# A change to a kernel

A Trainium2 kernel in Tile for eight cores. Each change is traced through the code before it is run; then its result is given, and at the end why.

## The inputs

From the reference program:

~~~python
D_MODEL = 1024
BATCH = 1
SEQ = 256
DEPTH = 1
DEC_BATCH = 1
DEC_SEQ = 2048
PAST_LEN = 256
GRID_W = 64
CONV_DIM = 512
CONV_WIDTH = 31
N_HEADS = 8
QK_NOPE = 64
QK_ROPE = 32
V_DIM = 64
Q_LORA = 256
KV_LORA = 128
N_EXPERTS = 16
EXPERT_FF = 512
EC_FACTOR = 2
ROPE_BASE = 10000.0
Q_BLOCK = 128
EPS = 1e-6
IN_SIZES = (2 * CONV_DIM, Q_LORA, KV_LORA, QK_ROPE, 2 * D_MODEL)
IN_COLS = sum(IN_SIZES)
IN_SPLITS = tuple(int(s) for s in np.cumsum(IN_SIZES)[:-1])
kernel_name = 'hybrid_conformer_mla_ec_moe_diffusion_step'
~~~

The reference program's inputs, by name, type and shape, before any split over the cores:

~~~text
x_prompt: bfloat16 [1, 256, 1024]
x_sample: bfloat16 [1, 2048, 1024]
cache_ckv: bfloat16 [1, 1, 256, 128]
cache_kpe: bfloat16 [1, 1, 256, 32]
c: bfloat16 [1, 1024]
c_ctx: bfloat16 [1024]
w_ada: bfloat16 [1, 1024, 6144]
b_ada: bfloat16 [1, 6144]
norm1: bfloat16 [1, 1024]
w_in: bfloat16 [1, 1024, 3488]
conv_dw: bfloat16 [1, 31, 512]
conv_dw_b: bfloat16 [1, 512]
conv_ln_g: bfloat16 [1, 512]
conv_ln_b: bfloat16 [1, 512]
w_conv_out: bfloat16 [1, 512, 1024]
q_norm: bfloat16 [1, 256]
w_qb: bfloat16 [1, 256, 768]
kv_norm: bfloat16 [1, 128]
w_kvb: bfloat16 [1, 128, 1024]
w_o_mla: bfloat16 [1, 512, 1024]
w_out: bfloat16 [1, 1024, 1024]
norm2: bfloat16 [1, 1024]
w_router: bfloat16 [1, 1024, 16]
w_e_gate: bfloat16 [1, 16, 1024, 512]
w_e_up: bfloat16 [1, 16, 1024, 512]
w_e_down: bfloat16 [1, 16, 512, 1024]
final_norm: bfloat16 [1024]
~~~

## The kernel

This version passes the check below. Parts that the changes do not touch are left out, as marked.

~~~python
import numpy as np
import ml_dtypes
import concourse.bass as bass
from concourse.libnrt import PhysicalAddress
from concourse.replica_groups import get_dma_mask_from_physical, logical_to_physical_core_id
from concourse import mybir
F32 = mybir.dt.float32
F32R = mybir.dt.float32r
F16 = mybir.dt.float16
BF16 = mybir.dt.bfloat16
I32 = mybir.dt.int32
U32 = mybir.dt.uint32
AF = mybir.ActivationFunctionType
OP = mybir.AluOpType
AX = mybir.AxisListType
ALL = ("core_a", "core_b", "hbm")
GROUPS = [list(range(8))]
EPS = 1e-6
def input_shard_spec():
    return {
        "w_ada": (None, None, ALL),
        "b_ada": (None, ALL),
        "w_qb": (None, None, ALL),
        "w_kvb": (None, None, ALL),
        "w_e_gate": (None, ALL, None, None),
        "w_e_up": (None, ALL, None, None),
        "w_e_down": (None, ALL, None, None),
    }
def _tables():
    n, half = 2048, 16
    rows = n // 64
    r = np.repeat(np.arange(rows), 64).astype(np.float32)
    c = np.tile(np.arange(64), rows).astype(np.float32)
    fr = (10000.0 ** (-np.arange(0, half, 2, dtype=np.float32) / half)).astype(np.float32)
    ar, ac = r[:, None] * fr, c[:, None] * fr
    cos = np.concatenate([np.cos(ar), np.cos(ar), np.cos(ac), np.cos(ac)], 1).astype(np.float32)
    sin = np.concatenate([-np.sin(ar), np.sin(ar), -np.sin(ac), np.sin(ac)], 1).astype(np.float32)
    tok = np.concatenate([cos, sin], 1)
    return tok, np.ascontiguousarray(tok.T)
def kernel(tc, ins, outs, dbg=None):
    nc = tc.nc
    P = 128
    tok_np, feat_np = _tables()
    bf = ml_dtypes.bfloat16
    c_tok = nc.inline_tensor(tok_np, name="c_tok")
    c_feat = nc.inline_tensor(feat_np, name="c_feat")
    c_id32 = nc.inline_tensor(np.eye(128, dtype=np.float32), name="c_id32")
    c_id16 = nc.inline_tensor(np.eye(128, dtype=np.float16), name="c_id16")
    c_idbf = nc.inline_tensor(np.eye(128).astype(bf), name="c_idbf")
    msk = np.ones((8, 128, 2), np.float32)
    msk[0, :, 0] = 0.0
    msk[7, :, 1] = 0.0
    c_msk = nc.inline_tensor(msk, name="c_msk")
    tri = np.triu(np.ones((128, 128)), 1).astype(bf)
    ones_ = np.ones((128, 128)).astype(bf)
    blk = np.kron(np.eye(2), np.ones((64, 64))).astype(bf)
    c_tri = nc.inline_tensor(np.concatenate([tri, ones_, blk], 1), name="c_tri")
    sel = np.zeros((128, 2, 128), np.float32)
    sel[0, 0, :] = 1.0
    sel[64, 1, :] = 1.0
    c_sel = nc.inline_tensor(sel.reshape(128, 256), name="c_sel")
    bsel = np.zeros((6, 130), np.float32)
    for a in range(2):
        bsel[3 * a:3 * a + 3, 64 * a:64 * a + 64] = 1.0
        bsel[3 * a:3 * a + 3, 128 + a] = 1.0
    c_bsel = nc.inline_tensor(bsel.astype(bf), name="c_bsel")
    NR = 4
    pst = np.zeros((128, NR), np.int32)
    for i in range(NR):
        pst[:, i] = (np.arange(128) % 64 + 1) << (24 - 6 * i)
    c_pst = nc.inline_tensor(pst, name="c_pst")
    caps = np.tile(np.array([256.0, 32.0], np.float32), (128, 1))
    c_caps = nc.inline_tensor(caps, name="c_caps")
    row = np.zeros((128, 18), np.int64)
    for ch in range(16):
        row[:, ch] = (ch % 2) * 1024 + (ch // 2) * 128 + np.arange(128)
    for ch in range(2):
        row[:, 16 + ch] = ch * 128 + np.arange(128)
    pay = np.stack([row // 64, row % 64], -1).astype(np.float16)
    c_pay = nc.inline_tensor(pay.reshape(128, 36), name="c_pay")
    x_s, x_p = ins["x_sample"], ins["x_prompt"]
    pid = nc.partition_id()
    pid_sp = nc.sync.partition_id()
    left = (pid + 7) % 8
    right = (pid + 1) % 8
    import contextlib
    es = contextlib.ExitStack()
    with es:
        const = es.enter_context(tc.tile_pool(name="const", bufs=1))
        dram = es.enter_context(tc.tile_pool(name="dram", bufs=1, space=bass.MemoryType.DRAM))
        ps = es.enter_context(tc.tile_pool(name="ps", bufs=4, space=bass.MemoryType.PSUM))
        wk = es.enter_context(tc.tile_pool(name="wk", bufs=2))
        arena = es.enter_context(tc.tile_pool(name="arena", bufs=1))
        def A(shape, dt, off, name):
            return arena.tile(shape, dt, name=name, offset=off)
        R2, R3, R4, R5, R6, R7, R8, R9, R10 = 55808, 88064, 103936, 112128, 122304, 135456, 144672, 149792, 157984
        def mmt(shape=None, dt=F32):
            return ps.tile(shape or [P, 512], dt, tag="mm", bufs=4, name="mmt")
        def dump(name, ap, eng=None):
            if dbg is not None and name in dbg:
                (eng or nc.sync).dma_start(dbg[name], ap)
        V, S, G, T = nc.vector, nc.scalar, nc.gpsimd, nc.tensor
        id32 = const.tile([P, P], F32, name="id32")
        id16 = const.tile([P, P], F16, name="id16")
        idbf = const.tile([P, P], BF16, name="idbf")
        vrows = const.tile([64, P], BF16, name="vrows")
        V.memset(vrows[:], 0.0)
        xt = A([P, 3, 1024], BF16, R2, "xt")
        wada = A([P, 8, 768], BF16, R2 + 29568, "wada")
        winA = A([P, 8, 1440], BF16, 0, "winA")
        winG = A([P, 8, 2048], BF16, 23040, "winG")
# ... lines 112 to 114 left out
        nc.sync.dma_start(vrows[8:16, :], ins["c_ctx"][:].rearrange("(k p) -> k p", p=P))
        nc.scalar.dma_start(idbf[:], c_idbf[:, :])
        nc.sync.dma_start(vrows[16:24, :], ins["norm1"][0, :].rearrange("(k p) -> k p", p=P))
        nc.scalar.dma_start(vrows[24:30, :], ins["b_ada"][0, :].rearrange("(k p) -> k p", p=P))
# ... lines 119 to 122 left out
        dwr = const.tile([31, 512], BF16, name="dwr")
        nc.gpsimd.dma_start(dwr[:], ins["conv_dw"][0])
        for k in range(0, 8, 2):
            (nc.sync if k % 4 == 0 else nc.scalar).dma_start(wada[:, k:k + 2, :], wsrc[:, k:k + 2, :])
        nc.sync.dma_start(xt[0:128, 1, :], x_s[0, bass.ds(pid * 256 + 66, 128), :])
        nc.sync.dma_start(xt[62:128, 0, :], x_s[0, bass.ds(pid * 256, 66), :])
        nc.sync.dma_start(xt[0:62, 2, :], x_s[0, bass.ds(pid * 256 + 194, 62), :])
        nc.sync.dma_start(xt[30:62, 0, :], x_p[0, bass.ds(pid * 32, 32), :])
        nc.sync.dma_start(xt[0:15, 0, :], x_p[0, bass.ds(left * 32 + 17, 15), :])
        nc.sync.dma_start(xt[15:30, 0, :], x_p[0, bass.ds(right * 32, 15), :])
# ... lines 133 to 137 left out
        qkg = const.tile([P, 384], BF16, name="qkg")
        nc.sync.dma_start(qkg[:, 0:256], ins["q_norm"][0:1, :].broadcast_to([P, 256]))
        nc.sync.dma_start(qkg[:, 256:384], ins["kv_norm"][0:1, :].broadcast_to([P, 128]))
        rtok = const.tile([P, 3, 64], F32, name="rtok")
        nc.sync.dma_start(rtok[:, 1:3, :], c_tok[bass.ds(pid * 256, 256), :].rearrange("(a p) f -> p a f", p=P))
        V.memset(rtok[:, 0, 0:32], 1.0)
        V.memset(rtok[:, 0, 32:64], 0.0)
        mask = const.tile([P, 2], F32, name="mask")
        nc.sync.dma_start(mask[:], c_msk[bass.ds(pid, 1), :, :].rearrange("o p t -> (o p) t"))
        wkv = const.tile([P, 128], BF16, name="wkv")
        nc.sync.dma_start(wkv[:], ins["w_kvb"][0])
        wqr = const.tile([P, 2, 96], BF16, name="wqr")
        nc.sync.dma_start(wqr[:], ins["w_qb"][0].rearrange("(k p) c -> p k c", p=P))
        cck = const.tile([P, 2, 128], BF16, name="cck")
        nc.sync.dma_start(cck[:], ins["cache_ckv"][0, 0].rearrange("(a p) f -> p a f", p=P))
        ckp = const.tile([P, 2, 32], BF16, name="ckp")
        nc.sync.dma_start(ckp[:], ins["cache_kpe"][0, 0].rearrange("(a p) f -> p a f", p=P))
        for h in range(2):
            nc.sync.dma_start(winA[:, :, 512 - 512 * h:1024 - 512 * h], wisrc[:, :, 512 - 512 * h:1024 - 512 * h])
        rfeat = A([P, 2048], F32, R9, "rfeat")
        nc.sync.dma_start(rfeat[64:128, :], c_feat[:, :])
        wco = A([P, 4, 1024], BF16, R4, "wco")
        for q4 in range(4):
            c0 = 1440 + q4 * 512
# ... lines 162 to 164 left out
        partS = dram.tile([2048, 1024], BF16, name="partS")
        partP = dram.tile([256, 1024], BF16, name="partP")
        zt = const.tile([P, 512], BF16, name="zt")
        V.memset(zt[:], 0.0)
        nc.sync.dma_start(partS[:].rearrange("(p a) (b d) -> p (a b) d", p=P, b=2), zt[:].unsqueeze(1).to_broadcast([P, 32, 512]))
        nc.sync.dma_start(partP[:].rearrange("(p a) (b d) -> p (a b) d", p=P, b=2), zt[:].unsqueeze(1).to_broadcast([P, 4, 512]))
        onesh = const.tile([P, P], F16, name="onesh")
        V.memset(onesh[:], 1.0 / 512)
        onesb = const.tile([P, P], BF16, name="onesb")
        V.memset(onesb[:], 1.0 / 512)
        epst = const.tile([P, 1], F32, name="epst")
        V.memset(epst[:], EPS)
        negh = const.tile([P, 4], F32, name="negh")
        V.memset(negh[:], -0.5)
        pv = mmt([P, 512], BF16)
        T.transpose(pv[:, 0:64], vrows[:], idbf[0:64, 0:64])
        vc = const.tile([P, 64], F32, name="vc")
        V.tensor_copy(vc[:], pv[:, 0:64])
        sg = wk.tile([P, 16], F32, name="sg")
        S.activation(sg[:], vc[:, 0:16], AF.Tanh, scale=0.5)
        sl = wk.tile([P, 16], F32, name="sl")
        V.scalar_tensor_tensor(sl[:], sg[:], 1.0, vc[:, 0:16], OP.add, OP.mult)
        V.tensor_scalar(sl[:], sl[:], 0.5, None, OP.mult)
        st = const.tile([P, 8, 4], F16, name="st")
# ... lines 189 to 195 left out
        mtmp = wk.tile([P, 6, 4], F32, name="mtmp")
        V.tensor_copy(mtmp[:].rearrange("p a b -> p (a b)"), pm[:, 0:24])
        mloc = const.tile([P, 6, 2], F32, name="mloc")
        V.tensor_tensor(mloc[:], mtmp[:, :, 0:2], mtmp[:, :, 2:4], OP.add)
        V.tensor_tensor(mloc[:], mloc[:], vc[:, 24:30].unsqueeze(2).to_broadcast([P, 6, 2]), OP.add)
        mall = const.tile([P, 8, 12], F32, name="mall")
        with tc.collective(replica_groups=GROUPS, shared_outs=[mall[:]], sems=1) as cc:
            (recv,) = cc.sems
            inc = cc.remote_dma_broadcast_einops(mall[:], mloc[:].rearrange("p a b -> p (a b)"), remote_sem=recv, repeat="R p f -> S p R f")
            cc.wait_inc(recv, inc, acquire=[mall[:]])
        ss = const.tile([P, 4], F32, name="ss")
        V.memset(ss[:], 1.0)
        rs = const.tile([P, 4], F32, name="rs")
        xT = A([P, 8, 348], F32, R2 + 18432, "xT")
        xs = [None] * 3
        for t in (1, 0, 2):
            n = 128 if t < 2 else 92
            junk = wk.tile([P, 1024], BF16, name="junk", bufs=1)
            S.activation(junk[0:n, :], xt[0:n, t, :], AF.Square, accum_out=ss[0:n, t:t + 1])
        G.tensor_scalar(rs[:], ss[:], 1.0 / 1024, EPS, OP.mult, OP.add)
        G.tensor_tensor(rs[:], rs[:], negh[:], OP.pow)
        for t in (1, 0, 2):
            n = 128 if t < 2 else 92
            xs[t] = A([P, 1024], F32, R2 + 6144 + t * 4096, f"xs{t}")
            V.tensor_scalar(xs[t][0:n, :], xt[0:n, t, :], rs[0:n, t:t + 1], None, OP.mult)
        for k in range(8):
            px = mmt()
            for t in range(3):
                n = 128 if t < 2 else 92
                T.transpose(px[:, t * 128:t * 128 + n], xs[t][0:n, k * 128:(k + 1) * 128], id32[0:n, 0:n])
            (S.copy if k % 2 else V.tensor_copy)(xT[:, k, :], px[:, 0:348])
        mv = mall[:].rearrange("p r (j w) -> p (r j) w", w=2)
        a1 = const.tile([P, 8, 2], F32, name="a1")
# ... lines 229 to 232 left out
        for k in range(8):
            htmp = wk.tile([P, 288], F32, name="htmp")
            for (a, b, w) in ((0, 62, 1), (62, 348, 0)):
                V.tensor_scalar(hh[:, k, a:b], xT[:, k, a:b], a1[:, k, w:w + 1], sh1[:, k, w:w + 1], OP.mult, OP.add)
            for (a, b, w) in ((30, 62, 1), (62, 318, 0)):
                S.activation(htmp[:, a - 30:b - 30], xT[:, k, a:b], AF.Identity, bias=sh1[:, k, w:w + 1], scale=a1[:, k, w:w + 1])
            G.tensor_tensor(hl[:, k, :], htmp[:], hh[:, k, 30:318], OP.subtract)
        for (a, m) in ((0, 0), (15, 1), (318, 0), (333, 1)):
# ... lines 241 to 243 left out
        TT = ((0, 32), (32, 128), (160, 128))
        kvout = const.tile([32, 160], BF16, name="kvout")
        qs = const.tile([P, 6], F32, name="qs")
        V.memset(qs[:], 1.0)
        qr = const.tile([P, 6], F32, name="qr")
        pqs = [ps.tile([P, 512], F32, tag=tg, bufs=2, name="pq") for tg in ("o", "o", "st")]
        for t, (o, n) in enumerate(TT):
            for k in range(8):
                T.matmul(pqs[t][0:n, 0:416], hh[:, k, 30 + o:30 + o + n], winA[:, k, 1024:1440], start=(k == 0), stop=False)
        qkvs = []
        for t, (o, n) in enumerate(TT):
# ... lines 255 to 259 left out
            junk = wk.tile([P, 1024], BF16, name="junk", bufs=1)
# ... lines 261 to 263 left out
        for t, (o, n) in enumerate(TT):
# ... lines 265 to 273 left out
            ksw = wk.tile([P, 32], F32, name="ksw")
# ... lines 275 to 294 left out
        kvd = dram.tile([32, 8, 160], BF16, name="kvd")
        with tc.collective(replica_groups=GROUPS, shared_outs=[gat[:], kvd[:]], sems=2) as cc:
            s0, s1 = cc.sems
            inc = cc.remote_dma_broadcast_einops(gat[:].rearrange("p r a b -> p r (a b)"), snd[:].rearrange("p a b -> p (a b)"), remote_sem=s0, repeat="R p f -> S p R f")
            inc2 = cc.remote_dma_broadcast_einops(kvd[:], kvout[:], remote_sem=s1, repeat="R p f -> S p R f")
            cc.wait_inc(s0, inc, acquire=[gat[:]])
            cc.wait_inc(s1, inc2, acquire=[kvd[:]])
        pdw = mmt([P, 512], BF16)
        for ch in range(4):
            T.transpose(pdw[:, ch * 32:ch * 32 + 31], dwr[:, ch * 128:(ch + 1) * 128], idbf[0:31, 0:31])
        dwT = const.tile([P, 4, 32], BF16, name="dwT")
        V.tensor_scalar(dwT[:, :, 0:31], pdw[:, 0:128].rearrange("p (a b) -> p a b", a=4)[:, :, 0:31], 0.5, None, OP.mult)
        hgb = const.tile([P, 8], F32, name="hgb")
# ... lines 308 to 316 left out
        for ch in range(4):
# ... lines 318 to 320 left out
            sgb = wk.tile([P, 348], F32, name="sgb", bufs=1)
# ... lines 322 to 327 left out
        def conv_taps():
            for ch in range(4):
                pc = ps.tile([P, 512], F32, tag="o", bufs=2, name="pc")
                for tap in range(31):
                    T.matmul(pc[:, 0:318], diags[ch][:, tap, :], vt[:, ch, tap:tap + 318], start=(tap == 0), stop=(tap == 30))
                    if tap % 4 == 3:
                        yield
                S.activation(cv[:, ch, 0:32], pc[:, 0:32], AF.Identity, bias=vc[:, 30 + ch:31 + ch])
                S.activation(cv[:, ch, 32:288], pc[:, 62:318], AF.Identity, bias=vc[:, 30 + ch:31 + ch])
                V.tensor_copy(cvh[:, ch, :], cv[:, ch, :])
                yield
# ... lines 339 to 362 left out
        mrow = const.tile([P, 2, 48], F32, name="mrow")
        V.tensor_copy(mrow[:], mv.rearrange("p g w -> p w g"))
        t2 = wk.tile([P, 2, 8], F32, name="t2")
# ... lines 366 to 371 left out
        mr = const.tile([96, P], F32, name="mr")
        V.tensor_copy(mr[:], pr[0:96, 0:128])
        mr16 = const.tile([96, P], F16, name="mr16")
        V.tensor_copy(mr16[:], pr[0:96, 0:128])
        mdram = dram.tile([2, 48, P], F32, name="mdram")
        nc.sync.dma_start(mdram[:].rearrange("w g p -> (w g) p"), mr[:])
        mdram16 = dram.tile([2, 48, P], F16, name="mdram16")
        nc.sync.dma_start(mdram16[:].rearrange("w g p -> (w g) p"), mr16[:])
        wq = const.tile([P, 2, 128], BF16, name="wq")
# ... lines 381 to 383 left out
        KA = A([97, 2560], F32R, 0, "KA")
        QA = A([97, 2304], F32R, 10240, "QA")
        ckT = A([P, 256], BF16, 19456, "ckT")
        ckP = A([P, 2, 8, 32], F16, 19968, "ckP")
        VA = A([P, 20, 128], F16, R8, "VA")
# ... lines 389 to 391 left out
        id32r = const.tile([P, P], F32R, name="id32r")
        V.tensor_copy(id32r[:], id32[:])
        one1 = const.tile([P, 1], F32, name="one1")
# ... lines 395 to 406 left out
        def cpr(h, a=0, n=256):
            return ckP[:, h, :, :].rearrange("p a b -> p (a b)")[:, a:a + n]
        QS = QA[:, 0:2048].rearrange("p (b r t) -> p r b t", b=4, r=8)
# ... lines 410 to 425 left out
        def build_q(m):
# ... lines 427 to 434 left out
            if m < 4:
                for r in range(2):
                    (S.copy if r else V.tensor_copy)(QS[0:64, 2 * m + r, :, :], pq[0:64, r * 256:r * 256 + 256].rearrange("p (b t) -> p b t", b=4))
                qm = wk.tile([P, 512], F32, name="qm", bufs=1)
# ... lines 439 to 460 left out
        def gate(j):
            pg = mmt()
            for k in range(8):
                T.matmul(pg[:, 0:288], winG[:, k, j * 128:128 + j * 128], hh[:, k, 30:318], start=(k == 0), stop=(k == 7))
            S.activation((cg if j < 8 else ga)[:, j % 8, :], pg[:, 0:288], AF.Tanh, scale=0.5)
        def wco_unit(j):
            pg = mmt()
            for k in range(4):
                T.matmul(pg[:, 0:288], wco[:, k, j * 128:(j + 1) * 128], cs[:, k, :], start=(k == 0), stop=(k == 3))
            V.scalar_tensor_tensor(cg[:, j, :], cg[:, j, :], 1.0, pg[:, 0:288], OP.add, OP.mult)
# ... lines 471 to 483 left out
        def gates():
            for j in range(16):
                gate(j)
                yield
        def wcos():
            for j in range(8):
                wco_unit(j)
                yield
        def chain(*gens):
            for g in gens:
                yield from g
        def merge(*streams):
            live = [[g, n, 0] for g, n in streams]
            while live:
                st_ = min(live, key=lambda z: z[2] / z[1])
                try:
                    next(st_[0])
                    st_[2] += 1
                except StopIteration:
                    live.remove(st_)
        def view(t_, a, t):
            o, n = TT[t]
            return t_[:, a * o:a * o + a * n].rearrange("p (a f) -> p a f", a=a)
        def pass1(b):
            tiles = range(16, 18) if b == 4 else range(4 * b, 4 * b + 4)
            keysets = [(2304, 256)] if b == 4 else [(i * 512, 512 if i < 4 else 256) for i in range(5)]
            for z in tiles:
                mx = wk.tile([P, 5], F32, name="mx", bufs=3)
# ... lines 512 to 523 left out
        def pass2(b, odst):
            chunks = range(18, 20) if b == 4 else range(18)
            n = 256 if b == 4 else 512
            po = ps.tile([P, 512], F32, tag="o", bufs=2, name="po")
            pend = []
            def pv(last):
                ch, pe, first = pend.pop(0)
                T.matmul(po[:, 0:n], VA[:, ch, :], pe[:, 0:n], start=first, stop=last)
            for i, ch in enumerate(chunks):
                pS = ps.tile([P, 512], F32, tag="st", bufs=2, name="pS")
                T.matmul(pS[:, 0:n], KA[:, ch * 128:(ch + 1) * 128], QA[:, b * 512:b * 512 + n], start=True, stop=True)
                pe = wk.tile([P, 512], F16, name="pe", bufs=4)
# ... lines 536 to 543 left out
        def epilogue(b, n, po, odst):
            nq = n // 128
            srow = wk.tile([65, 512], F32, name="srow", bufs=1)
# ... lines 547 to 551 left out
            rc4 = wk.tile([P, 4], F32, name="rc4")
            V.reciprocal(rc4[:, 0:nq], pr_[:, 0:nq])
            rrep = wk.tile([P, 4, 64], F32R, name="rrep", bufs=1)
# ... lines 555 to 559 left out
            rc = wk.tile([64, 512], F32, name="rc", bufs=1)
# ... lines 561 to 563 left out
        def exchange_o(t):
            src, dst = view(osb, 8, t), view(oal, 8, t)
            with tc.collective(replica_groups=GROUPS, shared_outs=[dst], sems=1) as cc:
                (s0,) = cc.sems
                inc = cc.remote_dma_broadcast_einops(dst, src, remote_sem=s0, rearrange="R p S f -> S p R f")
                cc.wait_inc(s0, inc, acquire=[dst])
        def tail(t):
            o, n = TT[t]
# ... lines 572 to 576 left out
            for g in range(2):
# ... lines 578 to 581 left out
                aog = wk.tile([P, 4, 128], F32, name="aog", bufs=1)
# ... lines 583 to 587 left out
            junk = wk.tile([P, 1024], BF16, name="junk", bufs=1)
            for hf in range(2):
# ... lines 590 to 594 left out
                V.tensor_tensor(x2[0:n, t, c], x2[0:n, t, c], xm[0:n, t, c], OP.add)
                S.activation(junk[0:n, c], x2[0:n, t, c], AF.Square, accum_out=s2[0:n, 2 * t + hf:2 * t + hf + 1])
                yield
            V.tensor_tensor(r2[0:n, t:t + 1], s2[0:n, 2 * t:2 * t + 1], s2[0:n, 2 * t + 1:2 * t + 2], OP.add)
# ... lines 599 to 601 left out
            for g in (0, 1):
                ph = mmt()
                for b in range(4):
                    T.transpose(ph[:, b * 128:b * 128 + n], x2[0:n, t, (g * 4 + b) * 128:(g * 4 + b + 1) * 128], id32[0:n, 0:n])
                p3 = ph[:].rearrange("p (b c) -> p b c", b=4)[:, :, 0:n]
                S.copy(x2T[:, g * 4:g * 4 + 4, 0:n], p3)
                yield
            h2 = A([P, 1024], F32, 47616, f"h2_{t}")
            h2b = wk.tile([P, 1024], BF16, name="h2b", tag="b2k")
            for hf in range(2):
                c = slice(hf * 512, (hf + 1) * 512)
                V.scalar_tensor_tensor(h2[0:n, c], x2[0:n, t, c], r2[0:n, t:t + 1], rowv["A2", w][0:n, c], OP.mult, OP.mult)
                if hf == 0:
                    pl = mmt()
                    for k in range(8):
# ... lines 617 to 619 left out
            lg = wk.tile([P, 16], F32, name="lg")
# ... lines 621 to 623 left out
            nm = wk.tile([P, 2], F32, name="nm")
            V.tensor_reduce(nm[0:n, 0:1], lg[0:n, :], AX.X, OP.max, negate=True)
            ex = wk.tile([P, 16], F32, name="ex")
            S.activation(ex[0:n, :], lg[0:n, :], AF.Exp, bias=nm[0:n, 0:1], accum_out=nm[0:n, 1:2])
            V.reciprocal(nm[0:n, 1:2], nm[0:n, 1:2])
            V.tensor_scalar(ex[0:n, :], ex[0:n, :], nm[0:n, 1:2], None, OP.mult)
            ex3 = wk.tile([P, 16, 3], BF16, name="ex3")
# ... lines 631 to 636 left out
            pt = mmt([P, 1024], BF16)
            T.transpose(pt[0:48, 0:n], ex3[0:n, :, :].rearrange("p a b -> p (a b)"), idbf[0:n, 0:n])
            V.tensor_copy(affT[:, o:o + n], pt[0:48, 0:n])
            yield
        def keep_warm(n):
            pw = mmt()
            for _ in range(n):
                T.matmul(pw[:], id16[:], rowv["g2", 0][:, 0:512], start=True, stop=True)
        def gather_h2(t):
            n = TT[t][1]
            dst = h2dP[:]
            with tc.collective(replica_groups=GROUPS, shared_outs=[dst], sems=1) as cc:
                (s0,) = cc.sems
                inc = cc.remote_dma_broadcast_einops(dst, h2d_in[t][:, :], remote_sem=s0, repeat="R t d -> S (R t) d")
                cc.wait_inc(s0, inc, acquire=[dst])
        def ov(t, b):
            return view(osb, 8, t) if t == 0 else view(osb, 8, t)[:, :, (b % 2) * 64:(b % 2) * 64 + 64]
        def run(g):
            for _ in g:
                pass
        def rest(t):
            yield from tail(t)
            if t == 0:
                gather_h2(t)
            yield
# ... lines 662 to 665 left out
        lp = es.enter_context(tc.tile_pool(name="lp", bufs=1))
        wo = A([P, 4, 1024], BF16, R2, "wo")
        nc.sync.dma_start(wo[:], ins["w_o_mla"][0].rearrange("(k p) c -> p k c", p=P))
        wout = A([P, 8, 1024], BF16, R2 + 8192, "wout")
        nc.sync.dma_start(wout[:], ins["w_out"][0].rearrange("(k p) c -> p k c", p=P))
        xm = A([P, 3, 1024], BF16, R2 + 24576, "xm")
        nc.sync.dma_start(xm[0:32, 0, :], x_p[0, bass.ds(pid * 32, 32), :])
        nc.sync.dma_start(xm[:, 1:3, :], x_s[0, bass.ds(pid * 256, 256), :].rearrange("(a p) f -> p a f", p=P))
        wr = lp.tile([P, 8, 16], BF16, name="wr")
        nc.sync.dma_start(wr[:], ins["w_router"][0].rearrange("(k p) c -> p k c", p=P))
        wr32 = lp.tile([P, 8, 16], F32, name="wr32")
        G.tensor_copy(wr32[:], wr[:])
        wrA = lp.tile([P, 2, 8, 16], F32, name="wrA")
# ... lines 679 to 683 left out
        crow = lp.tile([1, 160], F32, name="crow")
        V.memset(crow[:, 32:160], 1.0)
        V.tensor_copy(crow[:, 0:32], pcs[0:1, 0:32])
        pcs2 = mmt()
        T.matmul(pcs2[:, 0:32], crow[:, 32:160], crow[:, 0:32], start=True, stop=True)
        cstT = lp.tile([P, 32], F32, name="cstT")
        V.tensor_copy(cstT[:], pcs2[:, 0:32])
        rowv = {}
        for (nm, g0, dt, off) in (("g1", 16, F16, R3 + 8192), ("A2", 32, F32, R9), ("B2", 24, F32, R3), ("g2", 40, F16, R9 + 8192)):
            for w in range(2):
                sz = 4096 if dt == F32 else 2048
                rt_ = A([P, 1024], dt, off + w * sz, f"{nm}{w}")
                rowv[nm, w] = rt_
                src = (mdram if dt == F32 else mdram16)[w:w + 1, g0:g0 + 8, :].rearrange("w g p -> w (g p)")
                nc.sync.dma_start(rt_[:], src.broadcast_to([P, 1024]))
        triT = lp.tile([P, 384], BF16, name="triT")
        nc.sync.dma_start(triT[:], c_tri[:, :])
        selT = lp.tile([P, 256], F32, name="selT")
        nc.sync.dma_start(selT[:], c_sel[:, :])
        bselT = lp.tile([6, 130], BF16, name="bselT")
        nc.sync.dma_start(bselT[:], c_bsel[:, :])
        pstT = lp.tile([P, NR], I32, name="pstT")
        nc.sync.dma_start(pstT[:], c_pst[:, :])
        capT = lp.tile([P, 2], F32, name="capT")
        nc.sync.dma_start(capT[:], c_caps[:, :])
        payT = lp.tile([P, 18, 2, 4], F16, name="payT")
        payS = lp.tile([P, 18, 2], F16, name="payS")
# ... lines 711 to 713 left out
        iot = lp.tile([P, 256], F16, name="iot")
        G.iota(iot[:], [[1, 256]], base=0, channel_multiplier=0, allow_small_or_imprecise_dtypes=True)
        Z = A([P, 18, 97], F16, R3 + 12288, "Z")
        G.memset(Z[:], 0.0)
        p1s = chain(pass1(4), pass1(0), pass1(1), pass1(2), pass1(3))
        def take(g, n):
            for _ in range(n):
                try:
                    next(g)
                except StopIteration:
                    return
                yield
        merge((chain(conv_norm(), gates(), wcos()), 29), (take(p1s, 36), 36))
        we = []
        def load_w(e, which):
            off = ((23040, 31232, 39424), (47616, 0, 8192))[e][which]
            nm = ("w_e_gate", "w_e_up", "w_e_down")[which]
            t_ = A([P, 8, 512] if which < 2 else [P, 4, 1024], BF16, off, f"we{e}{which}")
            if e == 1:
                G.tensor_copy(t_[0:6, 0, 0:1], af[:, 0, 0:1])
            nc.sync.dma_start(t_[:], ins[nm][0, e].rearrange("(k p) c -> p k c", p=P))
            return t_
        we.append([load_w(0, i) for i in range(3)])
        fnb = A([P, 1024], BF16, R4 + 28672, "fnb")
        nc.sync.dma_start(fnb[:], ins["final_norm"][:].unsqueeze(0).broadcast_to([P, 1024]))
        osb = A([64, 8 * 288], F16, R4 + 12288, "osb")
        oal = A([64, 8 * 288], F16, R4 + 16896, "oal")
        oap = A([P, 4 * 288], F16, R4 + 21504, "oap")
        mix = A([P, 8, 288], F16, R4 + 23808, "mix")
        x2 = A([P, 3, 1024], F32, R4, "x2")
        s2 = lp.tile([P, 6], F32, name="s2")
        V.memset(s2[:], 1.0)
        r2 = lp.tile([P, 4], F32, name="r2")
        h2d_in = [dram.tile([n, 1024], BF16, name=f"h2d_in{t}") for t, (o, n) in enumerate(TT)]
        h2dS = dram.tile([2048, 1024], BF16, name="h2dS")
        h2dP = dram.tile([256, 1024], BF16, name="h2dP")
        affT = lp.tile([48, 288], BF16, name="affT")
        epi = []
        def flush():
            yield
            while epi:
                yield from epi.pop(0)
        def ex_o(t):
            yield from flush()
            exchange_o(t)
            yield
# ... lines 760 to 763 left out
        merge((pass2(3, ov(2, 3)), 19), (chain(flush(), rest(1)), 22))
        run(ex_o(2))
        run(tail(2))
        nc.sync.dma_start(outs[2][0, 0].rearrange("(r t) f -> t r f", r=8), kvd[:, :, 0:128])
        nc.sync.dma_start(outs[3][0, 0].rearrange("(r t) f -> t r f", r=8), kvd[:, :, 128:160])
        dump("x2", x2[:])
        af = A([6, 8, 288], BF16, R7 + 4608, "af")
        with tc.collective(replica_groups=GROUPS, shared_outs=[af[:], h2dS[0:1024, :], h2dS[1024:2048, :]], sems=3) as cc:
            i0 = cc.remote_dma_broadcast_einops(af[:], affT[:], remote_sem=cc.sems[0], rearrange="R (S a) f -> S a R f")
            cc.wait_inc(cc.sems[0], i0, acquire=[af[:]])
            for t in (1, 2):
                dst = h2dS[(t - 1) * 1024:t * 1024, :]
                i1 = cc.remote_dma_broadcast_einops(dst, h2d_in[t][:, :], remote_sem=cc.sems[t], repeat="R t d -> S (R t) d")
                cc.wait_inc(cc.sems[t], i1, acquire=[dst])
        ye = [None] * 3
        ye[0] = A([P, 2, 1024], BF16, 16384, "ye0")
        we.append([load_w(1, i) for i in range(3)])
        afb = A([P, 8, 288], F32, R2, "afb")
        afh = A([P, 8, 288], BF16, R7, "afh")
        x2r = [[A([P, 512], F32R, ((20480, R3 + 12800)[hf] if t == 0 else R4 + 18432 + (t - 1) * 4096 + hf * 2048), f"x2r{t}{hf}") for hf in range(2)] for t in range(3)]
        for r in range(8):
            pb = mmt()
            T.matmul(pb[:, 0:288], bselT[:, 0:128], af[:, r, :], start=True, stop=True)
            V.tensor_copy(afh[:, r, :], pb[:, 0:288].bitcast(BF16).rearrange("p (f two) -> p f two", two=2)[:, :, 1])
            S.copy(afb[:, r, :], pb[:, 0:288])
        for t in range(3):
            n = TT[t][1]
            for hf in range(2):
                S.copy(x2r[t][hf][0:n, :], x2[0:n, t, hf * 512:(hf + 1) * 512])
        pk = mmt()
        afp = lp.tile([6, 256], BF16, name="afp")
        G.tensor_copy(afp[:].rearrange("p (r t) -> p r t", r=8), af[:, :, 0:32])
        for ch in range(18):
            if ch < 16:
                src = af[:, ch // 2, 32 + (ch % 2) * 128:160 + (ch % 2) * 128]
            else:
                src = afp[:, (ch - 16) * 128:(ch - 15) * 128]
            T.matmul(pk[:, ch * 2:ch * 2 + 2], src, bselT[:, 128:130], start=True, stop=True)
        afk = lp.tile([P, 18, 2], F32, name="afk")
        V.tensor_copy(afk[:].rearrange("p a b -> p (a b)"), pk[:, 0:36])
        lo = lp.tile([P, 2], I32, name="lo")
        V.memset(lo[:], 0)
        cj = A([P, 8, 256], BF16, R2 + 25600, "cj")
        cjp = wk.tile([P, 8, 32], BF16, name="cjp", bufs=1)
        for i in range(NR):
            th = wk.tile([P, 2], I32, name="th")
            V.tensor_tensor(th[:], lo[:], pstT[:, i:i + 1].to_broadcast([P, 2]), OP.add)
            thf = th[:].bitcast(F32)
            cnt = wk.tile([P, 2], F32, name="cnt")
            src = afh if i < 2 else afb
            G.tensor_scalar(cjp[:], src[:, :, 0:32], thf[:, 1:2], None, OP.is_ge)
            V.tensor_scalar(cj[:], src[:, :, 32:288], thf[:, 0:1], None, OP.is_ge, OP.add, accum_out=cnt[:, 0:1])
            V.tensor_reduce(cnt[:, 1:2], cjp[:].rearrange("p a b -> p (a b)"), AX.X, OP.add)
            se = wk.tile([P, 2], BF16, name="se")
            V.tensor_tensor(se[:], cnt[:], capT[:], OP.is_ge)
            pn = mmt()
            T.matmul(pn[:, 0:2], triT[:, 256:384], se[:], start=True, stop=True)
            dl = wk.tile([P, 2], I32, name="dl")
            V.tensor_scalar(dl[:], pn[:, 0:2], float(1 << (24 - 6 * i)), None, OP.mult)
            V.tensor_tensor(lo[:], lo[:], dl[:], OP.add)
        pth = mmt()
        for e in range(2):
            T.matmul(pth[:, e * 2:e * 2 + 2], selT[:, e * 128:(e + 1) * 128], lo[:].bitcast(F32), start=True, stop=True)
        thr = lp.tile([P, 2, 2], F32, name="thr")
        V.tensor_copy(thr[:].rearrange("p a b -> p (a b)"), pth[:, 0:4])
        mk = lp.tile([P, 18, 2], BF16, name="mk")
        V.tensor_tensor(mk[:, 0:16, :], afk[:, 0:16, :], thr[:, :, 0].unsqueeze(1).to_broadcast([P, 16, 2]), OP.is_ge)
        V.tensor_tensor(mk[:, 16:18, :], afk[:, 16:18, :], thr[:, :, 1].unsqueeze(1).to_broadcast([P, 2, 2]), OP.is_ge)
        exc = lp.tile([P, 18, 2], BF16, name="exc")
        V.memset(exc[:], 0.0)
        ca = wk.tile([P, 16, 2], F32, name="ca")
        V.tensor_copy(ca[:], mk[:, 0:16, :])
        for sft in (1, 2, 4, 8):
            cb = wk.tile([P, 16, 2], F32, name="cb")
# ... lines 838 to 842 left out
        pp = mmt()
        T.matmul(pp[:, 0:36], triT[:, 0:128], mk[:].rearrange("p a b -> p (a b)"), start=True, stop=False)
        T.matmul(pp[:, 0:36], triT[:, 128:256], exc[:].rearrange("p a b -> p (a b)"), start=False, stop=True)
        pos = lp.tile([P, 18, 2], F32, name="pos")
        pf = pos[:].rearrange("p a b -> p (a b)")
# ... lines 848 to 852 left out
        ix = lp.tile([P, 6, 4], F32, name="ix")
        V.memset(ix[:], 0.0)
        idx = lp.tile([P, 6], I32, name="idx")
        val = lp.tile([P, 6], F32, name="val")
        for e in range(2):
            pidx = mmt()
            oh = A([P, 16, 256], F16, R2 + 9216 + e * 8192, f"oh{e}")
            ohp = lp.tile([P, 2, 32], F16, name="ohp", tag=f"ohp{e}")
            for ch in range(16):
                V.tensor_scalar(oh[:, ch, :], iot[:], pos[:, ch, e:e + 1], None, OP.is_equal)
            for ch in range(2):
                V.tensor_scalar(ohp[:, ch, :], iot[:, 0:32], pos[:, 16 + ch, e:e + 1], None, OP.is_equal)
            for hf in range(2):
                for ch in range(16):
                    T.matmul(pidx[:, hf * 4:hf * 4 + 4], oh[:, ch, hf * 128:(hf + 1) * 128], payT[:, ch, e, :], start=(ch == 0), stop=(ch == 15))
            for ch in range(2):
                T.matmul(pidx[0:32, 8:12], ohp[:, ch, :], payT[:, 16 + ch, e, :], start=(ch == 0), stop=(ch == 1))
            V.tensor_copy(ix[:, 3 * e:3 * e + 2, :].rearrange("p a b -> p (a b)"), pidx[:, 0:8])
            V.tensor_copy(ix[0:32, 3 * e + 2, :], pidx[0:32, 8:12])
            c = slice(3 * e, 3 * e + 3)
            V.scalar_tensor_tensor(idx[:, c], ix[:, c, 0], 64.0, ix[:, c, 1], OP.mult, OP.add)
            V.tensor_tensor(val[:, c], ix[:, c, 2], ix[:, c, 3], OP.add)
        keep_warm(0)
        for e in range(2):
# ... lines 877 to 879 left out
            for (g, n, c0) in groups:
                xg = A([P, 1024], BF16, R4 + 12288 + (g % 3) * 2048, f"xg{g}")
                nc.gpsimd.indirect_dma_start(out=xg[0:n, :], out_offset=None, in_=(h2dP if n == 32 else h2dS)[:], in_offset=bass.IndirectOffsetOnAxis(ap=idx[0:n, g:g + 1].bitcast(U32), axis=0))
                for hb in range(2):
                    px = mmt([P, 1024], BF16)
                    for b in range(4):
                        T.transpose(px[:, b * 128:b * 128 + n], xg[0:n, (hb * 4 + b) * 128:(hb * 4 + b + 1) * 128], idbf[0:n, 0:n])
                    p3 = px[:, 0:512].rearrange("p (b c) -> p b c", b=4)[:, :, 0:n]
                    (V.tensor_copy if hb else S.copy)(xgT[:, hb * 4:hb * 4 + 4, c0:c0 + n], p3)
            ac = A([P, 4, 288], BF16, R8 + e * 2304, f"ac{e}")
            for j in range(4):
# ... lines 891 to 896 left out
                sl_ = wk.tile([P, 288], F32, name="sl_")
                S.activation(sl_[:], pg[:, 0:288], AF.Silu)
                V.tensor_tensor(ac[:, j, :], sl_[:], pu[:, 0:288], OP.mult)
                if j == 0:
                    ye[1 + e] = A([P, 8, 1024], BF16, (R2, 23040)[e], f"ye{1 + e}")
            for (g, n, c0) in groups:
                ysb = A([P, 1024], BF16, R3 + 512 + g * 2048, f"ysb{g}")
                for hf in range(2):
                    py = mmt()
                    for k in range(4):
                        T.matmul(py[0:n, :], ac[:, k, c0:c0 + n], wd_[:, k, hf * 512:(hf + 1) * 512], start=(k == 0), stop=(k == 3))
                    c = slice(hf * 512, (hf + 1) * 512)
                    V.scalar_tensor_tensor(ysb[0:n, c], py[0:n, :], val[0:n, g:g + 1], rowv["g2", 1 if n == 32 else 0][0:n, c], OP.mult, OP.mult)
                nc.gpsimd.indirect_dma_start(out=(partP if n == 32 else partS)[:], out_offset=bass.IndirectOffsetOnAxis(ap=idx[0:n, g:g + 1].bitcast(U32), axis=0), in_=ysb[0:n, :], in_offset=None, compute_op=(OP.add if e == 1 else OP.bypass))
        sqd = lp.tile([1, 1], F32, name="sqd")
        S.activation(sqd[:], ac[0:1, 3, 0:1], AF.Square)
        S.activation(sqd[:], sqd[:], AF.Sqrt, bias=epst[0:1, 0:1])
        keep_warm(40)
        s3 = lp.tile([P, 6], F32, name="s3")
        ORD = (1, 2, 0)
        recv = [A([P, 8, 1024], BF16, (39424, R2 + 16384, 0)[t], f"recv{t}") for t in range(3)]
        nn = [TT[t][1] for t in range(3)]
        shared = [recv[t][0:nn[t]] for t in ORD] + [ye[t][:] for t in ORD]
        with tc.collective(replica_groups=GROUPS, shared_outs=shared, sems=8) as cc:
            inc = {}
            piece = {(1, 0): 3, (1, 1): 4, (2, 0): 5, (2, 1): 6, (0, 0): 7}
            for (t, hf), sm in piece.items():
                src = partP[:] if t == 0 else partS[(t - 1) * 1024:t * 1024, hf * 512:(hf + 1) * 512]
                dst = recv[t][0:32] if t == 0 else recv[t][:, :, hf * 512:(hf + 1) * 512]
                inc[t, hf] = cc.remote_dma_broadcast_einops(dst, src, remote_sem=cc.sems[sm], rearrange="R (S t) d -> S t R d")
            for t in ORD:
                o, n = TT[t]
                tm = A([P, 1024], F32, (R3, R9, R9 + 4096)[t], f"tm{t}")
                yo = ye[t][:, 0, :]
                junk = wk.tile([P, 1024], BF16, name="junk", bufs=1)
                for hf in range(2):
                    c = slice(hf * 512, (hf + 1) * 512)
                    if (t, hf) in piece:
                        cc.wait_inc(cc.sems[piece[t, hf]], inc[t, hf], acquire=[recv[t][0:n] if t == 0 else recv[t][:, :, c]])
                    pc = mmt()
                    T.matmul(pc[0:n, :], id32r[0:n, 0:n], x2r[t][hf][0:n, :], start=True, stop=False)
                    for r in range(8):
                        T.matmul(pc[0:n, :], idbf[0:n, 0:n], recv[t][0:n, r, c], start=False, stop=(r == 7))
                    S.activation(junk[0:n, c], pc[0:n, :], AF.Square, accum_out=s3[0:n, 2 * t + hf:2 * t + hf + 1])
                    V.tensor_tensor(tm[0:n, c], pc[0:n, :], fnb[0:n, c], OP.mult)
                rr = wk.tile([P, 1], F32, name="rr")
                V.tensor_tensor(rr[0:n, :], s3[0:n, 2 * t:2 * t + 1], s3[0:n, 2 * t + 1:2 * t + 2], OP.add)
                S.activation(rr[0:n, :], rr[0:n, :], AF.Sqrt, scale=1.0 / 1024, bias=epst[0:n, 0:1])
                V.reciprocal(rr[0:n, :], rr[0:n, :])
                S.activation(yo[0:n, 0:512], tm[0:n, 0:512], AF.Copy, scale=rr[0:n, 0:1])
                V.tensor_scalar(yo[0:n, 512:1024], tm[0:n, 512:1024], rr[0:n, 0:1], None, OP.mult)
                for arm in tc.SwitchCoreId([mybir.EngineType.Pool], n=128):
                    me = arm.logical % 8
                    root = arm.logical - me
                    root_phys = logical_to_physical_core_id(root, arm.node_id_4)
                    if me:
                        pa = PhysicalAddress.from_phys(root_phys, node_id=arm.node_id_4)
                        yd = ye[0][32 * (me % 4):32 * (me % 4) + 32, me // 4, :] if t == 0 else ye[t][:, me, :]
                        cc.remote_dma(yd, yo[0:n, :], remote_sem=cc.sems[t], pid=pa.pnc, routing_id=pa.rid, dma_engine_mask=get_dma_mask_from_physical(int(arm) % 128, root_phys))
                    else:
                        total = sum(bin(get_dma_mask_from_physical(logical_to_physical_core_id(root + r, arm.node_id_4), root_phys)).count("1") for r in range(1, 8))
                        cc.wait_inc(cc.sems[t], total, acquire=[ye[t][:]])
            with tc.If(pid_sp == 0):
                for t in ORD:
                    if t == 0:
                        nc.sync.dma_start(outs[0][0].rearrange("(a p) d -> p a d", a=2), ye[0][:])
                    else:
                        dst = outs[1][0].rearrange("(r t) d -> t r d", r=8)[(t - 1) * 128:t * 128]
                        nc.sync.dma_start(dst[:, 0:4], ye[t][:, 0:4])
                        nc.sync.dma_start(dst[:, 4:8], ye[t][:, 4:8])
~~~

## The check

Each version is built for the chip and then run in the instruction-level simulator with its race detector on. The run must end, and the outputs must be finite and agree with the reference within bounds. A version can fail by a data race, a semaphore race, a deadlock, NaN or inf, wrong values, a read of memory that it has not written, or a refusal by the build. The simulator fills memory that was never written with NaN and refuses most reads of bytes that still belong to an earlier tile. Tile gives a tile its slot at its first write; tiles of one tag take their slots in the order in which the code first writes them, while other ready work may be reordered; a deadlock over slots is found when the kernel is built. The race detector takes semaphore waits and drains, with what follows from them, as order. Queue order serves between TensorE's matmuls and transposes, except in the row-tile case below; on another engine it does not order a compute instruction's write after an earlier compute instruction's read, whatever the distance. It also counts as data races, when nothing orders them, two engines on one PSUM bank and 32-partition quadrant, reads included; two matmuls from different row tiles of one tiling mode into one bank and quadrant; and two Pool instructions in which different Q7 cores both read or both write the same 16 partitions, the cores being counted from each operand's start partition. A wait on an engine's compute instruction covers its earlier compute instructions. Most reads of SBUF or PSUM bytes last written under another tensor's name are refused, padding included.

## Change 1, to the kernel above

~~~diff
--- before.py
+++ after.py
@@ -63,6 +63,7 @@
     for a in range(2):
         bsel[3 * a:3 * a + 3, 64 * a:64 * a + 64] = 1.0
         bsel[3 * a:3 * a + 3, 128 + a] = 1.0
+    c_rep4 = nc.inline_tensor(np.kron(np.ones((4, 4)), np.eye(32)).astype(np.float32), name="c_rep4")
     c_bsel = nc.inline_tensor(bsel.astype(bf), name="c_bsel")
     NR = 4
     pst = np.zeros((128, NR), np.int32)
@@ -776,17 +777,27 @@
                 i1 = cc.remote_dma_broadcast_einops(dst, h2d_in[t][:, :], remote_sem=cc.sems[t], repeat="R t d -> S (R t) d")
                 cc.wait_inc(cc.sems[t], i1, acquire=[dst])
         ye = [None] * 3
-        ye[0] = A([P, 2, 1024], BF16, 16384, "ye0")
+        ye[0] = A([P, 8, 256], BF16, 16384, "ye0")
+        x2c0 = A([P, 256], F32, 20480, "x2c0")
+        fnb0 = A([P, 256], BF16, 22528, "fnb0")
+        for c4 in range(4):
+            cs4, cp4 = slice(c4 * 256, (c4 + 1) * 256), slice(c4 * 32, (c4 + 1) * 32)
+            nc.sync.dma_start(x2c0[cp4, :], x2[0:32, 0, cs4])
+            nc.sync.dma_start(fnb0[cp4, :], fnb[0:32, cs4])
+        rep4 = A([P, P], F32, R3 + 12800, "rep4")
+        nc.sync.dma_start(rep4[:], c_rep4[:, :])
         we.append([load_w(1, i) for i in range(3)])
         afb = A([P, 8, 288], F32, R2, "afb")
         afh = A([P, 8, 288], BF16, R7, "afh")
-        x2r = [[A([P, 512], F32R, ((20480, R3 + 12800)[hf] if t == 0 else R4 + 18432 + (t - 1) * 4096 + hf * 2048), f"x2r{t}{hf}") for hf in range(2)] for t in range(3)]
+        x2r = [None] + [[A([P, 512], F32R, R4 + 18432 + (t - 1) * 4096 + hf * 2048, f"x2r{t}{hf}") for hf in range(2)] for t in (1, 2)]
+        x2r0 = A([P, 256], F32R, 21504, "x2r0")
+        S.copy(x2r0[:], x2c0[:])
         for r in range(8):
             pb = mmt()
             T.matmul(pb[:, 0:288], bselT[:, 0:128], af[:, r, :], start=True, stop=True)
             V.tensor_copy(afh[:, r, :], pb[:, 0:288].bitcast(BF16).rearrange("p (f two) -> p f two", two=2)[:, :, 1])
             S.copy(afb[:, r, :], pb[:, 0:288])
-        for t in range(3):
+        for t in (1, 2):
             n = TT[t][1]
             for hf in range(2):
                 S.copy(x2r[t][hf][0:n, :], x2[0:n, t, hf * 512:(hf + 1) * 512])
@@ -913,54 +924,69 @@
         S.activation(sqd[:], sqd[:], AF.Sqrt, bias=epst[0:1, 0:1])
         keep_warm(40)
         s3 = lp.tile([P, 6], F32, name="s3")
-        ORD = (1, 2, 0)
-        recv = [A([P, 8, 1024], BF16, (39424, R2 + 16384, 0)[t], f"recv{t}") for t in range(3)]
-        nn = [TT[t][1] for t in range(3)]
-        shared = [recv[t][0:nn[t]] for t in ORD] + [ye[t][:] for t in ORD]
+        recv = [A([P, 8, 1024] if t else [P, 8, 256], BF16, (39424, R2 + 16384, 0)[t], f"recv{t}") for t in range(3)]
+        shared = [recv[t][:] for t in range(3)] + [ye[t][:] for t in range(3)]
         with tc.collective(replica_groups=GROUPS, shared_outs=shared, sems=8) as cc:
             inc = {}
-            piece = {(1, 0): 3, (1, 1): 4, (2, 0): 5, (2, 1): 6, (0, 0): 7}
+            piece = {(0, 0): 0, (1, 0): 1, (1, 1): 2, (2, 0): 3}
             for (t, hf), sm in piece.items():
-                src = partP[:] if t == 0 else partS[(t - 1) * 1024:t * 1024, hf * 512:(hf + 1) * 512]
-                dst = recv[t][0:32] if t == 0 else recv[t][:, :, hf * 512:(hf + 1) * 512]
-                inc[t, hf] = cc.remote_dma_broadcast_einops(dst, src, remote_sem=cc.sems[sm], rearrange="R (S t) d -> S t R d")
-            for t in ORD:
-                o, n = TT[t]
-                tm = A([P, 1024], F32, (R3, R9, R9 + 4096)[t], f"tm{t}")
+                if t == 0:
+                    inc[t, hf] = cc.remote_dma_broadcast_einops(recv[0][:], partP[:], remote_sem=cc.sems[sm], rearrange="R (S t) (c d) -> S (c t) R d", sizes={"c": 4})
+                else:
+                    cl = slice(hf * 512, (hf + 1) * 512) if t == 1 else slice(0, 1024)
+                    inc[t, hf] = cc.remote_dma_broadcast_einops(recv[t][:, :, cl], partS[(t - 1) * 1024:t * 1024, cl], remote_sem=cc.sems[sm], rearrange="R (S t) d -> S t R d")
+            sem_near, sem_far = {0: 4, 1: 4, 2: 6}, {0: 4, 1: 5, 2: 7}
+            for t in range(3):
+                W = 512 if t else 256
+                tm = A([P, 1024] if t else [P, 256], F32, (R3 + 13312, R9, R9 + 4096)[t], f"tm{t}")
                 yo = ye[t][:, 0, :]
                 junk = wk.tile([P, 1024], BF16, name="junk", bufs=1)
-                for hf in range(2):
-                    c = slice(hf * 512, (hf + 1) * 512)
+                for hf in range(2 if t else 1):
+                    c = slice(hf * W, (hf + 1) * W)
                     if (t, hf) in piece:
-                        cc.wait_inc(cc.sems[piece[t, hf]], inc[t, hf], acquire=[recv[t][0:n] if t == 0 else recv[t][:, :, c]])
+                        cc.wait_inc(cc.sems[piece[t, hf]], inc[t, hf], acquire=[recv[t][:, :, c] if t == 1 else recv[t][:]])
                     pc = mmt()
-                    T.matmul(pc[0:n, :], id32r[0:n, 0:n], x2r[t][hf][0:n, :], start=True, stop=False)
+                    T.matmul(pc[:, 0:W], id32r[:], x2r[t][hf][:] if t else x2r0[:], start=True, stop=False)
                     for r in range(8):
-                        T.matmul(pc[0:n, :], idbf[0:n, 0:n], recv[t][0:n, r, c], start=False, stop=(r == 7))
-                    S.activation(junk[0:n, c], pc[0:n, :], AF.Square, accum_out=s3[0:n, 2 * t + hf:2 * t + hf + 1])
-                    V.tensor_tensor(tm[0:n, c], pc[0:n, :], fnb[0:n, c], OP.mult)
+                        T.matmul(pc[:, 0:W], idbf[:], recv[t][:, r, c], start=False, stop=(r == 7))
+                    S.activation(junk[:, c], pc[:, 0:W], AF.Square, accum_out=s3[:, 2 * t + hf:2 * t + hf + 1])
+                    V.tensor_tensor(tm[:, c], pc[:, 0:W], fnb[:, c] if t else fnb0[:], OP.mult)
                 rr = wk.tile([P, 1], F32, name="rr")
-                V.tensor_tensor(rr[0:n, :], s3[0:n, 2 * t:2 * t + 1], s3[0:n, 2 * t + 1:2 * t + 2], OP.add)
-                S.activation(rr[0:n, :], rr[0:n, :], AF.Sqrt, scale=1.0 / 1024, bias=epst[0:n, 0:1])
-                V.reciprocal(rr[0:n, :], rr[0:n, :])
-                S.activation(yo[0:n, 0:512], tm[0:n, 0:512], AF.Copy, scale=rr[0:n, 0:1])
-                V.tensor_scalar(yo[0:n, 512:1024], tm[0:n, 512:1024], rr[0:n, 0:1], None, OP.mult)
+                if t:
+                    V.tensor_tensor(rr[:], s3[:, 2 * t:2 * t + 1], s3[:, 2 * t + 1:2 * t + 2], OP.add)
+                    ssq = rr
+                else:
+                    ssq = mmt()
+                    T.matmul(ssq[:, 0:1], rep4[:], s3[:, 0:1], start=True, stop=True)
+                S.activation(rr[:], ssq[:, 0:1], AF.Sqrt, scale=1.0 / 1024, bias=epst[:])
+                V.reciprocal(rr[:], rr[:])
+                if t:
+                    S.activation(yo[:, 0:512], tm[:, 0:512], AF.Copy, scale=rr[:, 0:1])
+                    V.tensor_scalar(yo[:, 512:1024], tm[:, 512:1024], rr[:, 0:1], None, OP.mult)
+                else:
+                    V.tensor_scalar(yo, tm[:], rr[:, 0:1], None, OP.mult)
                 for arm in tc.SwitchCoreId([mybir.EngineType.Pool], n=128):
                     me = arm.logical % 8
                     root = arm.logical - me
                     root_phys = logical_to_physical_core_id(root, arm.node_id_4)
                     if me:
                         pa = PhysicalAddress.from_phys(root_phys, node_id=arm.node_id_4)
-                        yd = ye[0][32 * (me % 4):32 * (me % 4) + 32, me // 4, :] if t == 0 else ye[t][:, me, :]
-                        cc.remote_dma(yd, yo[0:n, :], remote_sem=cc.sems[t], pid=pa.pnc, routing_id=pa.rid, dma_engine_mask=get_dma_mask_from_physical(int(arm) % 128, root_phys))
+                        sm = cc.sems[(sem_near if me < 4 else sem_far)[t]]
+                        cc.remote_dma(ye[t][:, me, :], yo, remote_sem=sm, pid=pa.pnc, routing_id=pa.rid, dma_engine_mask=get_dma_mask_from_physical(int(arm) % 128, root_phys))
                     else:
-                        total = sum(bin(get_dma_mask_from_physical(logical_to_physical_core_id(root + r, arm.node_id_4), root_phys)).count("1") for r in range(1, 8))
-                        cc.wait_inc(cc.sems[t], total, acquire=[ye[t][:]])
+                        near, far = (sum(bin(get_dma_mask_from_physical(logical_to_physical_core_id(root + r, arm.node_id_4), root_phys)).count("1") for r in rs_) for rs_ in (range(1, 4), range(4, 8)))
+                        if t == 1:
+                            cc.wait_inc(cc.sems[4], near + near + far, acquire=[ye[0][:], ye[1][:, 0:4]])
+                            cc.wait_inc(cc.sems[5], far, acquire=[ye[1][:, 4:8]])
+                        elif t == 2:
+                            cc.wait_inc(cc.sems[6], near, acquire=[ye[2][:, 0:4]])
+                            cc.wait_inc(cc.sems[7], far, acquire=[ye[2][:, 4:8]])
             with tc.If(pid_sp == 0):
-                for t in ORD:
-                    if t == 0:
-                        nc.sync.dma_start(outs[0][0].rearrange("(a p) d -> p a d", a=2), ye[0][:])
-                    else:
-                        dst = outs[1][0].rearrange("(r t) d -> t r d", r=8)[(t - 1) * 128:t * 128]
-                        nc.sync.dma_start(dst[:, 0:4], ye[t][:, 0:4])
-                        nc.sync.dma_start(dst[:, 4:8], ye[t][:, 4:8])
+                dst = outs[1][0].rearrange("(r t) d -> t r d", r=8)
+                o0 = outs[0][0].rearrange("(r t) (c d) -> c t r d", r=8, c=4)
+                nc.sync.dma_start(dst[0:128, 0:4], ye[1][:, 0:4])
+                for c4 in range(4):
+                    nc.sync.dma_start(o0[c4], ye[0][c4 * 32:(c4 + 1) * 32])
+                nc.sync.dma_start(dst[0:128, 4:8], ye[1][:, 4:8])
+                nc.sync.dma_start(dst[128:256, 0:4], ye[2][:, 0:4])
+                nc.sync.dma_start(dst[128:256, 4:8], ye[2][:, 4:8])
~~~

### Trace

1. Hunks in order.
- Constant `c_rep4`, [128,128] fp32.
- `ye[0]` becomes [P,8,256]. New tiles `x2c0`, `fnb0` and `rep4` are filled by sync DMAs.
- `x2r[0]` is replaced by `x2r0` at 21504. The `x2r` copy loop runs over (1, 2).
- `recv[0]` becomes [P,8,256]. `piece` now uses sems 0-3, with one piece for t=2 and the partP piece first.
- The loop order is 0, 1, 2. Tile t=0 is laid out as 4 chunks × 32 tokens on 128 partitions, with tm0 at R3+13312 and an extra `mm` tile `ssq`.
- Gather sems are 4-7, split near (cores 1-3) and far (4-7), and the root's waits are regrouped.
- The output DMAs are reordered, with four for `o0`.

2. Arena bytes near 16384. `ye0` takes 8·256·2 = 4096 bytes, 16384-20480. `x2c0` takes 1024, to 21504. `x2r0` takes 1024, to 22528. `fnb0` takes 512, to 23040, where `we00` begins. None overlap each other. Earlier printed holders are winA (0-23040), QA (to 19456), ckT and ckP (to 20992), which serve the projection and attention work before this point. Only 22528-23040 is newly used; the printed holder there is winA. Some arena allocations are in left-out lines and are not judged.

3. Arena bytes at R3. `rep4` is 512 bytes, R3+12800 to R3+13312. tm0 is 1024 bytes, R3+13312 to R3+14336 = 102400, below R4 = 103936. The last `ysb` (g=5) spans R3+10752 to R3+12800, so it ends where rep4 starts. `recv1` spans 72192 to 88576 = R3+512. With t=0 now first, a tm0 left at R3 would have fallen on live recv1 bytes; the new offset avoids it. Z covers this area, but it was allocated for the attention phase, and rep4 is written after tail(2).

4. The other large tiles. recv0 is at 39424-43520, above ye2 (23040-39424) and over `we02`, whose matmuls precede the collective. recv2 is at 0-16384, ending where ye0 starts. All bytes read by t=0 are within these extents.

5. Who writes the new names? `x2c0[cp4, :] <- x2[0:32, 0, cs4]` for c4=0 gives partitions 0-31 from columns 0-255; c4=3 gives partitions 96-127 from columns 768-1023. All 128 are filled. `fnb0` fills the same way from `fnb`, which was broadcast to 128 rows. Both copies keep their dtype, so sync may issue them; the Trainium skill's DMA page restricts casts and accumulates to GpSimd, and these are plain copies. `S.copy(x2r0[:], x2c0[:])` follows all four writes as a Tile dependency, and writes F32R as the old code's copies did. x2 row block 0 comes from the tail for t=0, before this.

6. The partP exchange. The source is [256,1024]; "R (S t) (c d) -> S (c t) R d" with S=8, c=4 gives t=32, d=256. The destination is [128,8,256], which is recv0 exactly. Token t, chunk c lands at partition 32c+t, matching x2c0. Does the new (c t) grouping address SBUF legally? The DMA page warns that an SBUF pattern whose non-leading dim steps partitions mis-addresses. Here the grouped name is one leading partition dim of `recv[0][:]`, and the split falls on the DRAM source. How the helper lowers it is not printed, so this is a residual doubt and not a finding.

7. Completion of the recv pieces. t=0 waits sem 0 with `acquire=[recv[0][:]]`. t=1, hf=0 and hf=1 wait sems 1 and 2, each acquiring its 512 columns. t=2 has only (2,0) on sem 3, sent with `slice(0, 1024)`; its hf=0 wait acquires all of recv2, so hf=1 without a wait reads landed bytes. Each sem has one wait and one broadcast.

8. The t=0 arithmetic. W=256: the identity matmul on [128,256] F32R opens the group, then 8 bf16 matmuls with `recv[0][:, r, 0:256]` accumulate, r=7 stopping. It uses 1024 bytes of one bank. The Square writes `s3[:, 0:1]` on all 128 partitions. `rep4[k,m]` is 1 where k and m agree mod 32, so `ssq[m]` is the sum of the four chunk sums, which is the full 1024-column sum for that token. Both operands are fp32, as in the passing crow matmul. ScalarE may read PSUM. `rr` is then [128,1] and scales tm0 into `yo`, [128,256]. For t=1, 2 the old n was already 128, and `ssq = rr` feeds the same Sqrt.

9. Can the extra `mm` tile block? The tag has 4 slots. The order is pc(0), ssq, pc(1,0), pc(1,1), pc(2,0), pc(2,1). The fifth and the sixth each need a slot that an earlier holder has released: pc(0)'s is released after Square and the tm product, ssq's after Sqrt. Of pc(0)'s readers, the ssq matmul waits only for the Square. None of these depends on a later matmul, so no cycle arises. ScalarE and VectorE both read pc's bank, and Tile serializes same-bank pairs.

10. The gather semaphores, on the root. Sem 4 receives t=0 from cores 1-7 (near + far) and t=1 from cores 1-3 (near). The sole wait is `near + near + far`, the complete total. Could t=1 increments stand in for missing t=0 ones? Only if the total were smaller than all increments; it equals them, so every one is required. Sem 5 gets far (t=1), sem 6 near (t=2), sem 7 far (t=2), each waited in full. The counts use the same mask popcount that sizes each sender's `dma_engine_mask`. The root's t=0 arm emits nothing, and its wait moved to t=1, acquiring `ye[0][:]` there.

11. Output reads. `dst[0:128, 0:4]` reads ye1[:,0:4], acquired with sem 4; `ye[1][:, 4:8]` with sem 5; ye2's halves with 6 and 7; ye0 with sem 4. All waits precede `tc.If` in the code. Slot 0 of each is written locally by `yo`, and the DMA depends on that write. `o0[c4]` is [32,8,256] as t r d, matching `ye[0][c4*32:(c4+1)*32]`; token 32r+t is the order of the former placement (128·(me//4) + 32·(me%4) + t).

12. Leftovers. `nn` and `ORD` go, and no printed line still uses them. `o` and `n` are not used in the rewritten loop. The generator over `rs_` sees `root`, `root_phys` and `arm` as closures. Sems 0-7 match `sems=8`.

13. Weighing. No printed line gives a race, stale read or wrong shape. The riskiest new access is the read of ye0, whose arrival shares sem 4 with t=1; `cc.wait_inc(cc.sems[4], near + near + far, ...)` closes it by demanding every increment. The doubt left is how the (c t) regrouping is lowered, with mis-addressing or a build refusal as the alternatives. A pass is the forecast.

Verdict before the run: it passes the check (chance of passing: 77 in 100).

### Result

The version passed the check.

## Why change 1 passed

A near version deadlocked:

~~~text
concourse.bass_interp.DeadlockException: Deadlock detected!
Tile tm0_3147 (needed by I-3161, InstTensorTensor from kernel.py::953) is waiting for a slot of tag 'offset=88064 bytes=1024 bufs=1 align_bytes=32' of pool 'arena' (bufs=1); live tiles on the bytes of that tag's free slots: recv1_3139.
Tile mmt_3475 (needed by I-3476, InstMatmult from kernel.py::949) is waiting for a slot of tag 'mm' of pool 'ps' (bufs=4); all of that tag's slots are held by mmt_3150, mmt_3284, mmt_3297, mmt_3463.
If the tiles on a line above must be live at the same time, raise bufs= for their tag or give some of them another tag.
[cut]
~~~

From that version to this one:

~~~diff
--- before.py
+++ after.py
@@ -939,5 +939,5 @@
             for t in range(3):
                 W = 512 if t else 256
-                tm = A([P, 1024] if t else [P, 256], F32, (R3, R9, R9 + 4096)[t], f"tm{t}")
+                tm = A([P, 1024] if t else [P, 256], F32, (R3 + 13312, R9, R9 + 4096)[t], f"tm{t}")
                 yo = ye[t][:, 0, :]
                 junk = wk.tile([P, 1024], BF16, name="junk", bufs=1)
~~~

The place most easily broken was the bytes of `tm0`. `recv1` starts at R2+16384 = 72192 and takes 8·1024·2 = 16384 bytes, ending at 88576, which is R3+512. The near version kept `tm0` at R3 = 88064, so its 1024 bytes share the first 512 with `recv1`.

The change also moves t=0 first. `recv1` is already live for the exchange, so the t=0 product needs bytes that stay live at least until the later t=1 matmuls have read them. In the message, `tm0_3147` waits on live `recv1_3139`, and `mmt_3475` finds all four `mm` slots held. Likely the first holder, `mmt_3150`, is t=0's `pc`, whose product writes `tm0`. Whether all the t=1 matmuls had been placed, and what else, if anything, kept `recv1` live, is not printed.

In the kernel before, `tm0` at R3 also overlapped `recv1`, but `ORD = (1, 2, 0)` wrote it after t=1 had read `recv1`.

Now `R3 + 13312` places it at 101376 to 102400: above `rep4`, which ends at R3+13312, and below R4 = 103936. The only line that differs is this offset. The rule, from the message: a tile cannot take its slot while another live tile holds those bytes.

The trace in hindsight. Step 3 decided it: "a tm0 left at R3 would have fallen on live recv1 bytes; the new offset avoids it". That is the near version's fault, with the right 512-byte overlap. Step 9 treats the `mm` slots without linking them to `tm0`'s bytes, though the message shows the two waits together; its no-cycle conclusion holds for this offset.

The result settles step 6's doubt for build and simulator: the `(c t)` regrouping was accepted and gave right values. On a chip it is not run. Step 2 left the unprinted arena allocations unjudged; the build found no deadlock there. Step 10's totals also held.

To carry over. When a change reorders work over tiles at fixed arena offsets, recompute each early tile's byte range against buffers that a collective has already made live, and check whether freeing them needs work that comes later.
